# A change to a kernel

A Trainium2 kernel in Tile. Each change is traced through the code before it is run; then its result is given, and at the end why.

## The inputs

From the reference program:

~~~python
D_MODEL = 1024
BATCH = 1
SEQ = 1024
DEPTH = 1
CHUNK = 64
GMLP_BLOCK = 128
GMLP_GROUPS = 4
GMLP_WIDTH = D_MODEL
GMLP_GROUP_DIM = GMLP_WIDTH // GMLP_GROUPS
SB_HEADS = 16
SB_HEAD_DIM = 64
SB_WIDTH = SB_HEADS * SB_HEAD_DIM
SB_QBLOCK = 128
D_FF = 2816
N_BRANCHES = 2
D_IN = 2 * GMLP_WIDTH + 3 * SB_WIDTH + N_BRANCHES * D_MODEL
EPS = 1e-6
kernel_name = "hybrid_gmlp_stickbreaking_macaron_block"
_drawn_inputs = setup_inputs
def setup_inputs(seed: int = 0) -> dict:
    key = jax.random.key(seed)
    ks = jax.random.split(key, 24)
    f32 = jnp.float32
    def nrm(k, shape, fan_in):
        return jax.random.normal(k, shape, f32) * (fan_in ** -0.5)
    def gain(k, shape):
        return 1.0 + 0.05 * jax.random.normal(k, shape, f32)
    L = DEPTH
    return {
        "x": jax.random.normal(ks[0], (BATCH, SEQ, D_MODEL), f32),
        "ff1_norm": gain(ks[1], (L, D_MODEL)),
        "ff1_w_gate": nrm(ks[2], (L, D_MODEL, D_FF), D_MODEL),
        "ff1_w_up": nrm(ks[3], (L, D_MODEL, D_FF), D_MODEL),
        "ff1_w_down": nrm(ks[4], (L, D_FF, D_MODEL), D_FF),
        "mix_norm": gain(ks[5], (L, D_MODEL)),
        "w_in": nrm(ks[6], (L, D_MODEL, D_IN), D_MODEL),
        "b_gate": 0.05 * jax.random.normal(ks[7], (L, N_BRANCHES * D_MODEL), f32),
        "gmlp_ln_g": gain(ks[8], (L, GMLP_GROUPS, GMLP_GROUP_DIM)),
        "gmlp_ln_b": 0.05 * jax.random.normal(ks[9], (L, GMLP_GROUPS, GMLP_GROUP_DIM), f32),
        "gmlp_w_s": nrm(ks[10], (L, GMLP_GROUPS, GMLP_BLOCK, GMLP_BLOCK), GMLP_BLOCK),
        "gmlp_b_s": 1.0 + 0.1 * jax.random.normal(ks[11], (L, GMLP_GROUPS, GMLP_BLOCK), f32),
        "w_branch_a": nrm(ks[12], (L, GMLP_WIDTH, D_MODEL), GMLP_WIDTH),
        "w_branch_b": nrm(ks[13], (L, SB_WIDTH, D_MODEL), SB_WIDTH),
        "w_out": nrm(ks[14], (L, D_MODEL, D_MODEL), D_MODEL),
        "ff2_norm": gain(ks[15], (L, D_MODEL)),
        "ff2_w_gate": nrm(ks[16], (L, D_MODEL, D_FF), D_MODEL),
        "ff2_w_up": nrm(ks[17], (L, D_MODEL, D_FF), D_MODEL),
        "ff2_w_down": nrm(ks[18], (L, D_FF, D_MODEL), D_FF),
        "final_norm": gain(ks[19], (D_MODEL,)),
    }
def setup_inputs(seed=0):
    import zlib
    import numpy as np
    out = dict(_drawn_inputs(seed))
    spreads = {}
    factors = {'b_gate': 5.74, 'gmlp_ln_g': 4.546, 'gmlp_ln_b': 4.081, 'ff2_norm': 3.284}
    for name, (base, spread) in spreads.items():
        noise = np.random.default_rng([zlib.crc32(name.encode()), seed]).standard_normal(out[name].shape)
        drawn = base * np.exp(spread * noise) if base else spread * noise
        out[name] = __import__('jax').numpy.asarray(drawn.astype(out[name].dtype))
    for name, factor in factors.items():
        out[name] = (out[name] * factor).astype(out[name].dtype)
    return out
~~~

## The kernel

This version passes the check below. Parts that the changes do not touch are left out, as marked.

~~~python
from contextlib import ExitStack
import concourse.bass as bass
import concourse.tile as tile
from concourse import mybir
from concourse.masks import make_identity
F32 = mybir.dt.float32
F32R = mybir.dt.float32r
AF = mybir.ActivationFunctionType
ALU = mybir.AluOpType
PSUM = bass.MemoryType.PSUM
P = 128
S = 1024
D = 1024
DFF = 2816
NK = D // P
NT = S // P
HALF = 512
NHEAD = 16
HD = 64
EPS = 1e-6
XNF, XNB = 7, 5
GAT = 4
KPB, BTB, WTB, DVB = 3, 6, 3, 4
FCH = 2
C_U, C_V, C_Q, C_K, C_VV, C_GA, C_GB = 0, 1024, 2048, 3072, 4096, 5120, 6144
class Kernel:
    def __init__(self, ctx, tc, a, out):
        self.tc, self.nc, self.a, self.out, self.ctx = tc, tc.nc, a, out, ctx
        pool = lambda name, bufs, **k: ctx.enter_context(tc.tile_pool(name=name, bufs=bufs, **k))
        self.dram = pool("dram", 1, space=bass.MemoryType.DRAM)
        self.const = pool("const", 1)
        self.hp = pool("hp", 4)
        self.wp = pool("wp", 1, reuse_waits="tile")
    def mixer_psum(self, tag, name):
        bufs = {"p0": 3, "p1": 2, "p2": 2, "p3": 1}[tag]
        return self.ps.tile([P, HALF], F32, tag=tag, bufs=bufs, name=name)
    def load_w(self, src, a, b, early=False):
        nc = self.nc
        raw = self.wp.tile([P, 1024], F32, tag="raw", bufs=2, name="raw")
        nc.sync.dma_start(out=raw.rearrange("p (a b) -> p a b", a=a), in_=src)
        hi, lo = (self.wp.tile([P, 1024], F32R, tag="wf", bufs=6, name="wf") for _ in range(2))
        nc.scalar.copy(hi, raw)
        (nc.gpsimd if early else nc.vector).tensor_tensor(lo, raw, hi.bitcast(F32), op=ALU.subtract)
        return hi.rearrange("p (a b) -> p a b", a=a), lo.rearrange("p (a b) -> p a b", a=a)
    def load_cols(self, w, c0, kt0=0, nk=NK, n=P, early=False):
        src = w[kt0 * P:(kt0 + nk) * P, c0:c0 + n].rearrange("(k p) c -> p k c", p=P)
        return self.load_w(src, nk, n, early)
    def mm3(self, ps, lh, ll, rh, rl, first, last):
        mm = self.nc.tensor.matmul
        mm(ps, lhsT=lh, rhs=rh, start=first, stop=False)
        mm(ps, lhsT=lh, rhs=rl, start=False, stop=False)
        mm(ps, lhsT=ll, rhs=rh, start=False, stop=last)
    def split(self, hi, lo, src):
        self.nc.scalar.copy(hi, src)
        self.nc.vector.tensor_tensor(lo, src, hi.bitcast(F32), op=ALU.subtract)
    def proj_t(self, tag, wh, wl, half, rhs=None):
        ps = self.psum(tag, "pj")
        for k in range(NK):
            rh, rl = rhs(k, half) if rhs else (self.h[half][part][:, k, :] for part in range(2))
            self.mm3(ps, wh[:, k, :], wl[:, k, :], rh, rl, k == 0, k == NK - 1)
        return ps
    def proj_halves(self, *ws):
        ps = [self.psum("p0", "pj") for _ in ws]
        for q in range(2):
            qs = slice(q * 256, q * 256 + 256)
            for o, (wh, wl) in zip(ps, ws):
                for k in range(NK):
                    self.mm3(o[:, qs], wh[:, k, :], wl[:, k, :], *(self.h[0][part][:, k, qs] for part in range(2)), k == 0, k == NK - 1)
        return ps
    def utile(self, name, dt=F32, shape=(P, HALF)):
        return self.up.tile(list(shape), dt, tag="u", name=name)
    def gtile(self, name, dt=F32):
        return self.gp.tile([P, HALF], dt, tag="v", bufs=8, name=name)
    def rstd(self, x2, sq):
        nc = self.nc
        ss = self.np_.tile([P, 2], F32, tag="ss", bufs=2, name="ss")
        for i in range(2):
            nc.scalar.activation(sq, x2[i], AF.Square, accum_out=ss[:, i:i + 1])
        r = self.np_.tile([P, 2], F32, tag="rs", bufs=2, name="rs")
        nc.vector.tensor_scalar(r[:, 0:1], ss[:, 0:1], ss[:, 1:2], 1.0 / D, op0=ALU.add, op1=ALU.mult)
        nc.vector.tensor_scalar(r[:, 0:1], r[:, 0:1], EPS, None, op0=ALU.add)
        nc.gpsimd.tensor_tensor(r[:, 1:2], r[:, 0:1], self.neghalf, op=ALU.pow)
        return r[:, 1:2]
    def normed(self, x, gain, tiles, offload, sq=None):
        nc = self.nc
        far = [i for i in range(2) if i >= 2 - offload]
        for i in far:
            nc.gpsimd.tensor_tensor(tiles[i], x[i], gain[i], op=ALU.mult)
        r = self.rstd(x, sq if offload == 2 else tiles[0])
        for i in range(2):
            if i in far:
                nc.scalar.activation(tiles[i], tiles[i], AF.Copy, scale=r)
            else:
                nc.vector.scalar_tensor_tensor(tiles[i], x[i], r, gain[i], op0=ALU.mult, op1=ALU.mult)
    def gain(self, g):
        t = [self.utile("gain") for _ in range(2)]
        for i in range(2):
            self.nc.sync.dma_start(out=t[i], in_=g[i * HALF:(i + 1) * HALF].partition_broadcast(P))
        return t
    def new_h(self):
        return [[self.hp.tile([P, NK, HALF], F32R, tag="h", name=f"h{half}{part}") for part in range(2)] for half in range(2)]
    def norm_t(self, x, t, gain, h):
        half, c = t // 4, (t % 4) * P
        xns = [self.np_.tile([P, HALF], F32, tag="xn", bufs=XNF, name="xn") for _ in range(2)]
        self.normed(x, gain, xns, 1)
        def finish():
            for i, ps in enumerate(self.transposed(xns)):
                o = [h[half][part][:, i * 4:i * 4 + 4, c:c + P] for part in range(2)]
                self.split(o[0], o[1], ps.rearrange("p (k c) -> p k c", k=4))
        return finish
    def form(self, pool, tag, bufs, src, sub=None):
        f = pool.tile([P, 2, HALF], F32R, tag=tag, bufs=bufs, name=tag)
        self.nc.scalar.copy(f[:, 0, :], src)
        (sub or self.nc.vector.tensor_tensor)(f[:, 1, :], src, f[:, 0, :].bitcast(F32), op=ALU.subtract)
        return f
    def sums(self, tile, a11, a12, a21, a22):
        tt = self.nc.vector.tensor_tensor
        s1, s2, s3, s4 = (tile() for _ in range(4))
        tt(s1, a21, a22, op=ALU.add)
        tt(s2, s1, a11, op=ALU.subtract)
        tt(s3, a11, a21, op=ALU.subtract)
        tt(s4, a12, s2, op=ALU.subtract)
        return s1, s2, s3, s4
    def mm3f(self, ps, lh, ll, rh, rl, first, last):
        mm = self.nc.tensor.matmul
        mm(ps, lhsT=lh, rhs=rh, start=first, stop=False, skip_group_check=True)
        mm(ps, lhsT=lh, rhs=rl, start=False, stop=False, skip_group_check=True)
        mm(ps, lhsT=ll, rhs=rh, start=False, stop=last, skip_group_check=True)
    def transposed(self, xn):
        ps = []
        for i in range(2):
            p = self.psum("p2", "nt")
            for k in range(4):
                self.nc.tensor.transpose(p[:, k * P:(k + 1) * P], xn[i][:, k * P:(k + 1) * P], self.ident)
            ps.append(p)
        return ps
    def put(self, form, t, src, sub):
        c = (t % 4) * P
        hi, lo = form[:, :, 0, c:c + P], form[:, :, 1, c:c + P]
        r3 = src.rearrange("p (k c) -> p k c", k=4)
        self.nc.scalar.copy(hi, r3)
        sub(lo, r3, hi.bitcast(F32), op=ALU.subtract)
    def first_forms(self):
        return {n: self.hp.tile([P, 4, 2, HALF], F32R, tag="h", name=n) for n in ("B11", "B21", "T1", "T2")}
    def held(self, T, name, t):
        return T[name][:, :, 0, (t % 4) * P:(t % 4 + 1) * P].bitcast(F32)
    def lo_forms(self, t, xn, T):
        for name, hold, n in zip(("B11", "B21"), ("T1", "T2"), self.transposed(xn)):
            self.put(T[name], t, n, self.nc.vector.tensor_tensor)
            c = (t % 4) * P
            hi, lo = (T[name][:, :, part, c:c + P].bitcast(F32) for part in range(2))
            self.nc.gpsimd.tensor_tensor(self.held(T, hold, t).bitcast(F32R), hi, lo, op=ALU.add)
    def hi_forms(self, t, xn, T, tmp):
        tt, pt = self.nc.vector.tensor_tensor, self.nc.gpsimd.tensor_tensor
        n = self.transposed(xn)
        b11, b21 = self.held(T, "T1", t), self.held(T, "T2", t)
        r3 = lambda y: y.rearrange("p (k c) -> p k c", k=4)
        t1, t2, t3, t4 = (tmp("t", 4) for _ in range(4))
        tt(r3(t1), r3(n[0]), b11, op=ALU.subtract)
        tt(t2, n[1], t1, op=ALU.subtract)
        self.put(T["B22"], t, n[1], tt)
        tt(r3(t3), r3(t2), b11, op=ALU.subtract)
        self.put(T["T1"], t, t1, tt)
        tt(r3(t4), r3(t2), b21, op=ALU.subtract)
        self.put(T["T2"], t, t2, tt)
        self.put(T["T4"], t, t4, pt)
        self.put(T["T3"], t, t3, tt)
    def ffn(self, xsrc, gain_src, wg, wu, wd, before, after, T=None):
        nc, tc, tt = self.nc, self.tc, self.nc.vector.tensor_tensor
        nff, nj, nhead = DFF // P, DFF // P // 2, 4
        ready = T is not None
        scratch = {n: self.dram.tile([nj * P, D], F32, name=f"{self.stage}_{n}") for n in ("a11a12", "s2s1", "s3s4", "a22t4", "t2t1", "t3")}
        def dst(n, j, i=None):
            cs = slice(0, D) if i is None else slice(i * HALF, (i + 1) * HALF)
            return scratch[n][j * P:(j + 1) * P, cs]
        cut = lambda y: [y[:, i * HALF:(i + 1) * HALF] for i in range(2)]
        with ExitStack() as outer:
            fps = outer.enter_context(tc.tile_pool(name="fps", bufs=8, space=PSUM, reuse_waits="tile"))
            self.psum = lambda tag, name: fps.tile([P, HALF], F32, tag="ps", name=name)
            bp = outer.enter_context(tc.tile_pool(name="bp", bufs=1, reuse_waits="tile"))
            count = {"raw": 0, "wf": 0}
            def rawt():
                count["raw"] += 1
                own = count["raw"] % 2 == 0
                return (bp if own else self.wp).tile([P, D], F32, tag="raw", bufs=2, name="raw")
            def wform(src, sub=None):
                count["wf"] += 1
                own = count["wf"] % 4 == 0
                return self.form(bp if own else self.wp, "wf", 2 if own else 6, src, sub)
            with tc.tile_pool(name="tp", bufs=3, reuse_waits="tile") as tp, tc.tile_pool(name="pg", bufs=1, reuse_waits="tile") as pg:
                T = T or self.first_forms()
                T.update({n: tp.tile([P, 4, 2, HALF], F32R, tag="h", name=n) for n in ("T3", "T4", "B22")})
                def weights(w, f):
                    r = rawt()
                    nc.sync.dma_start(out=r.rearrange("p (k c) -> p k c", k=NK), in_=w[:, f * P:(f + 1) * P].rearrange("(k p) c -> p k c", p=P))
                    return cut(r)
                def passes(ps, f, right, first, last=True, cs=slice(0, HALF)):
                    for k in range(4):
                        ks = slice(k * P, (k + 1) * P)
                        self.mm3f(ps[:, cs], f[:, 0, ks], f[:, 1, ks], T[right][:, k, 0, cs], T[right][:, k, 1, cs], first and k == 0, last and k == 3)
                def product(ps, src, right, first, last=True):
                    passes(ps, wform(src), right, first, last)
                def head(f, sub=None):
                    gate = weights(wg, f)
                    return [gate, [wform(g, sub) for g in gate], self.psum("ps", "pb"), None]
                def head_part(h, cs=slice(0, HALF)):
                    first = cs.start == 0
                    h[3] = h[3] or self.psum("ps", "pa")
                    passes(h[2], h[1][0], "B11", first, True, cs)
                    passes(h[3], h[1][1], "B21", first, True, cs)
                def head_end(h):
                    gate, _, b, a = h
                    glo = pg.tile([P, HALF], F32, tag="glo", bufs=4, name="glo")
                    nc.scalar.copy(glo, b)
                    tt(glo, a, glo, op=ALU.add)
                    return gate, b, glo
                with tc.tile_pool(name="pre", bufs=1, reuse_waits="tile") as pre, tc.manual_schedule(engines={mybir.EngineType.PE, mybir.EngineType.SP}):
                    tmp = lambda tag, bufs: pre.tile([P, HALF], F32, tag=tag, bufs=bufs, name=tag)
                    self.np_ = pre
                    gain = pre.tile([P, D], F32, tag="gain", name="gain")
                    x, heads = {}, {}
                    def load(t):
                        x[t] = pre.tile([P, D], F32, tag="xr", bufs=3, name="xr")
                        nc.sync.dma_start(out=x[t], in_=xsrc[t * P:(t + 1) * P, :])
                    def norm(t):
                        xn = [tmp("xn", 4) for _ in range(2)]
                        self.normed(cut(x[t]), cut(gain), xn, 1 if t < 4 else 2, tmp("sq", 1) if t >= 4 else None)
                        return xn
                    pool = nc.gpsimd.tensor_tensor
                    q = [slice(i * 256, (i + 1) * 256) for i in range(2)]
                    full = lambda f: heads.update({f: head_end(heads[f])})
                    if ready:
                        heads[0], heads[1] = head(0, pool), head(1, pool)
                        nc.sync.dma_start(out=gain, in_=gain_src.partition_broadcast(P))
                        for t in (4, 5, 6):
                            load(t)
                        work = {4: 0, 5: 1, 6: 2, 7: 3}
                    else:
                        load(0)
                        nc.sync.dma_start(out=gain, in_=gain_src.partition_broadcast(P))
                        load(1), load(2)
                        heads[0] = head(0, pool)
                        load(3)
                        heads[1] = head(1, pool)
                        self.lo_forms(0, norm(0), T)
                        self.lo_forms(1, norm(1), T)
                        head_part(heads[0], q[0])
                        load(4)
                        self.lo_forms(2, norm(2), T)
                        head_part(heads[1], q[0])
                        load(5)
                        self.lo_forms(3, norm(3), T)
                        load(6)
                        for f in range(2):
                            head_part(heads[f], q[1])
                            full(f)
                        work = {5: 2, 6: 3}
                    for t in range(4, NT):
                        xn = norm(t)
                        if t in work:
                            f = work[t]
                            if f not in heads:
                                heads[f] = head(f, pool)
                            head_part(heads[f])
                            full(f)
                        if t == 4:
                            load(7)
                        self.hi_forms(t, xn, T, tmp)
                with tc.tile_pool(name="pa", bufs=1, reuse_waits="tile") as pa:
                    tile = lambda tag, bufs: pa.tile([P, HALF], F32, tag=tag, bufs=bufs, name=tag)
                    def gated(g, u):
                        s = tile("gs", 2)
                        nc.scalar.activation(s, g, AF.Sigmoid)
                        nc.vector.scalar_tensor_tensor(s, g, 0.5, s, op0=ALU.mult, op1=ALU.mult)
                        tt(u, u, s, op=ALU.mult)
                        return u
                    def tail(f, gate, b, glo):
                        a11, a12 = weights(wg, f) if f < nhead else gate
                        a21, a22 = weights(wu, f)
                        s1, s2, s3, s4 = self.sums(lambda: tile("ws", 3), a11, a12, a21, a22)
                        product(b, s2, "T2", False)
                        w = tile("pe", 3)
                        nc.scalar.copy(w, b)
                        d = self.psum("ps", "pd")
                        product(d, s1, "T1", True)
                        product(b, s3, "T3", False)
                        v = tile("pe", 3)
                        nc.scalar.copy(v, b)
                        e = self.psum("ps", "pe")
                        product(e, a22, "T4", True)
                        uhi, ulo = tile("act", 5), tile("act", 5)
                        tt(uhi, d, v, op=ALU.add)
                        product(d, s4, "B22", False)
                        tt(ulo, v, e, op=ALU.subtract)
                        lo = gated(glo, ulo)
                        tt(w, d, w, op=ALU.add)
                        return lo, gated(w, uhi)
                    def pairs():
                        return [pa.tile([P, D], F32, tag="as", bufs=3, name="as") for _ in range(2)]
                    def left_sums(j, a11, a12, a21, a22):
                        s21, s34 = pairs()
                        self.sums(iter((s21[:, HALF:], s21[:, :HALF], s34[:, :HALF], s34[:, HALF:])).__next__, a11, a12, a21, a22)
                        for n, i, y in (("a11a12", 0, a11), ("a11a12", 1, a12), ("a22t4", 0, a22), ("s2s1", None, s21), ("s3s4", None, s34)):
                            nc.sync.dma_start(out=dst(n, j, i), in_=y)
                    def right_sums(j):
                        r = [rawt() for _ in range(2)]
                        for i in range(2):
                            nc.sync.dma_start(out=r[i], in_=wd[(2 * j + i) * P:(2 * j + i + 1) * P, :])
                        (b11, b12), (b21, b22) = cut(r[0]), cut(r[1])
                        t21, t34 = pairs()
                        (t2, t1), (t3, t4) = cut(t21), cut(t34)
                        tt(t1, b12, b11, op=ALU.subtract)
                        tt(t2, b22, t1, op=ALU.subtract)
                        tt(t3, b22, b12, op=ALU.subtract)
                        tt(t4, t2, b21, op=ALU.subtract)
                        for n, i, y in (("t2t1", None, t21), ("t3", 0, t3), ("a22t4", 1, t4)):
                            nc.sync.dma_start(out=dst(n, j, i), in_=y)
                    for f in range(nff):
                        if f not in heads:
                            heads[f] = head(f)
                            head_part(heads[f])
# ... lines 322 to 328 left out
            with tc.tile_pool(name="pb", bufs=1, reuse_waits="tile") as pb:
                self.np_ = pb
                x = [pb.tile([P, D], F32, tag="x", bufs=NT, name="x") for _ in range(NT)]
                xh = lambda t, i: x[t][:, i * HALF:(i + 1) * HALF]
                def pair(src):
                    r = rawt() if len(src) == 1 else pb.tile([P, D], F32, tag="rw", bufs=3, name="rw")
                    for i, y in enumerate(src):
                        o = r if len(src) == 1 else r[:, i * HALF:(i + 1) * HALF]
                        nc.sync.dma_start(out=o if len(y.shape) == 2 else o.rearrange("p (r c) -> p r c", r=2), in_=y)
                    return cut(r)
                def pform(j, src):
                    return wform(src) if j % 2 == 0 else self.form(pb, "pf", 8, src)
                def step(fl, fr, bank, t, first, last):
                    ts = slice(t * P, (t + 1) * P)
                    self.mm3f(bank, fl[:, 0, ts], fl[:, 1, ts], fr[:, 0, :], fr[:, 1, :], first, last)
                banks = lambda: [self.psum("ps", "pd") for _ in range(4)]
                def two(left, right, A, B, fresh):
                    for j in range(nj):
                        (la, lb), (ra, rb) = pair(left(j)), pair(right(j))
                        fs = [pform(j, y) for y in (la, ra, lb, rb)]
                        for t in range(4):
                            step(fs[0], fs[1], A[t], t, j == 0 and "A" in fresh, j == nj - 1)
                            step(fs[2], fs[3], B[t], t, j == 0 and "B" in fresh, j == nj - 1)
                A, B = banks(), banks()
# ... lines 353 to 359 left out
                B = banks()
# ... lines 361 to 366 left out
                gain = pb.tile([P, D], F32, tag="gain", name="gain")
# ... lines 368 to 371 left out
                def late(n, src):
                    return self.form(pb, "pf", 8, src) if n < 8 else self.form(bp, "wf", 2, src)
                def last(js, ts, load=True):
                    for j in js:
                        if load:
                            fs[j] = [late((j - 6) * 2 + i, y) if j >= 6 else wform(y) for i, y in enumerate(pair([dst("a22t4", j)]))]
                        for t in ts:
                            step(*fs[j], A[t], t, j == 0, j == nj - 1)
# ... lines 380 to 397 left out
    def piece(self, x, act, wds, t, i, tags):
        c = (t % 4) * P
        ps = self.psum(tags[t % 2], "pd")
        for k in range(FCH):
            ah, al = act[k]
            self.mm3(ps, ah[:, c:c + P], al[:, c:c + P], wds[i][0][:, k, :], wds[i][1][:, k, :], k == 0, k == FCH - 1)
        self.nc.vector.tensor_tensor(x[t][i], ps, x[t][i], op=ALU.add)
    def attention(self, ap, ydram):
        nc, w_in = self.nc, self.a["w_in"][0]
        def proj_v(quad):
            units = [self.load_cols(w_in, C_VV + quad * 256, kt0, 4, 256) for kt0 in (0, 4)]
            vt = []
            for t in range(NT):
# ... lines 411 to 419 left out
                v = pool.tile([P, 4, 2, HD], F32R, tag="v", bufs=8, name="v")
# ... lines 421 to 423 left out
        def proj_qk(pair):
            lo, hi = slice(0, HD), slice(HD, P)
            kl = [ap.tile([P, S], F32R, tag="kl", bufs=3, name="kl") for _ in range(2)]
            q = [ap.tile([P, S], F32R, tag="q", bufs=3, name="q") for _ in range(2)]
            kh = [ap.tile([P, S], F32R, tag="kh", bufs=3, name="kh") for _ in range(2)]
# ... lines 429 to 443 left out
        def head(hd, q, kh, kl, vt):
            hq, e = hd % 4, hd % 2
            own = slice(e * HD, e * HD + HD)
            other = slice(HD - e * HD, P - e * HD)
            for c in range(4):
                if c % 2 == 0:
                    av = self.psum("p3", "av")
                wts = []
                for b in (2 * c, 2 * c + 1):
                    kend = (b + 1) * P
                    kp = ap.tile([P, S], F32, tag="kp", bufs=KPB, name="kp")
                    bts = []
                    for s0 in range(0, kend, HALF):
                        n = min(HALF, kend - s0)
                        z = self.psum("p0", "z")
                        nc.tensor.matmul(z[:, :n], lhsT=q[:, b * P:(b + 1) * P], rhs=kh[:, s0:s0 + n], start=True, stop=False)
                        nc.tensor.matmul(z[:, :n], lhsT=q[:, b * P:(b + 1) * P], rhs=kl[:, s0:s0 + n], start=False, stop=True)
                        bt = ap.tile([P, HALF], F32, tag="bt", bufs=BTB, name="bt")
                        nc.scalar.activation(kp[:, s0:s0 + n], z[:, :n], AF.Sigmoid, scale=-(HD ** -0.5))
                        nc.scalar.activation(bt[:, :n], z[:, :n], AF.Sigmoid, scale=HD ** -0.5)
                        bts.append(bt)
                    dk = kp[:, b * P:kend]
                    db = bts[-1][:, (b % 4) * P:(b % 4 + 1) * P]
                    for d, fill in ((dk, 1.0), (db, 0.0)):
                        nc.gpsimd.affine_select(d, d, pattern=[[-1, P]], compare_op=ALU.is_gt, fill=fill, base=0, channel_multiplier=1)
                    rev = kp[:, 0:kend][:, ::-1]
                    nc.vector.tensor_tensor_scan(rev, rev, rev, 1.0, op0=ALU.mult, op1=ALU.bypass)
                    for i, bt in enumerate(bts):
                        n = min(HALF, kend - 1 - i * HALF)
                        eng = nc.vector if i == 1 and b >= DVB else nc.gpsimd
                        eng.tensor_tensor(bt[:, :n], bt[:, :n], kp[:, i * HALF + 1:i * HALF + 1 + n], op=ALU.mult)
                    wts.append(bts)
                ac = (c % 2) * 256
                for j0 in range(0, 2 * c + 2, 2):
                    diag = j0 == 2 * c
                    n = 384 if diag else 512
                    tr = self.psum("p2", "tr")
                    for jj in range(2):
                        j = j0 + jj
                        for bb in range(2):
                            if diag and jj == 1 and bb == 0:
                                continue
                            o = jj * 256 + bb * P - (P if diag and jj == 1 else 0)
                            nc.tensor.transpose(tr[:, o:o + P], wts[bb][j // 4][:, (j % 4) * P:(j % 4 + 1) * P], self.ident)
                    wt = ap.tile([P, 2, HALF], F32R, tag="wt", bufs=WTB, name="wt")
                    self.split(wt[:, 0, :n], wt[:, 1, :n], tr[:, :n])
                    for jj in range(2):
                        lhs = vt[j0 + jj][:, hq].rearrange("p t d -> p (t d)")
                        o0 = P if diag and jj == 1 else 0
                        for part in range(2):
                            nc.tensor.matmul(
                                av[:, ac + o0:ac + 256], lhsT=lhs, rhs=wt[:, part, jj * 256:jj * 256 + 256 - o0],
                                start=j0 + jj + part == 0, stop=diag and jj == 1 and part == 1,
                            )
                if c % 2 == 1:
                    cs = slice((c // 2) * HALF, (c // 2 + 1) * HALF)
                    y = ap.tile([P, HALF], F32, tag="y", bufs=1, name="y")
                    nc.scalar.copy(y[own, :], av[other, :])
                    nc.vector.tensor_tensor(y[own, :], av[own, :], y[own, :], op=ALU.add)
                    nc.sync.dma_start(out=ydram[hd * HD:(hd + 1) * HD, cs], in_=y[own, :])
# ... lines 504 to 514 left out
    def gmlp(self, bs):
        nc, a, w_in = self.nc, self.a, self.a["w_in"][0]
        def uv_part(g):
# ... lines 518 to 522 left out
            for b in range(NT):
# ... lines 524 to 531 left out
                vg = self.np_.tile([P, 256], F32, tag="xn", bufs=XNB, name="vg")
                nc.scalar.activation(vg, ps[:, :256], AF.Gelu)
                st = self.np_.tile([P, 6], F32, tag="st", bufs=2, name="st")
                nc.vector.bn_stats(st, vg)
                mv = self.np_.tile([P, 4], F32, tag="mv", bufs=2, name="mv")
# ... lines 537 to 547 left out
        def u_part(g, i, ut):
            wh, wl = self.load_cols(w_in, C_U + g * 256 + i * P)
            for half in range(2):
                ps = self.proj_t("p0", wh, wl, half)
                ut[i, half] = self.utile("ut")
                nc.scalar.activation(ut[i, half], ps, AF.Gelu)
        def mixing(g):
            raw = self.np_.tile([P, P], F32, tag="xn", bufs=XNB, name="wsraw")
            nc.sync.dma_start(out=raw, in_=a["gmlp_w_s"][0, g])
            ps = self.psum("p2", "wst")
            nc.tensor.transpose(ps[:, :P], raw, self.ident)
            wt = self.utile("wm", F32R, (P, 2, P))
            self.split(wt[:, 0, :], wt[:, 1, :], ps[:, :P])
            nc.vector.memset(wt[64:P, :, 0:64].bitcast(F32), 0.0)
            return wt
        pa = {}
        for g in range(4):
            wm = mixing(g)
            vl, ut = uv_part(g)
            ya = {}
            for half in range(2):
                for i in range(2):
                    ps = self.psum("p2", "sm")
                    for b in range(4):
                        vh, vlo = (vl[half * 4 + b][:, part, i * P:(i + 1) * P] for part in range(2))
                        self.mm3(ps[:, b * P:(b + 1) * P], vh, vlo, wm[:, 0, :], wm[:, 1, :], True, True)
                    pv = ps.rearrange("p (b t) -> p b t", b=4)
                    nc.vector.tensor_tensor(pv, pv, bs[:, g:g + 1, :].broadcast_to([P, 4, P]), op=ALU.add)
                    nc.vector.tensor_tensor(ps, ps, ut[i, half], op=ALU.mult)
                    ya[i, half] = self.utile("yah", F32R), self.utile("yal", F32R)
                    self.split(*ya[i, half], ps)
            for c in range(2):
                wh, wl = self.load_cols(a["w_branch_a"][0], c * HALF, 2 * g, 2, HALF)
                for d in range(4 * c, 4 * c + 4):
                    ds = slice((d - 4 * c) * P, (d - 4 * c + 1) * P)
                    for half in range(2):
                        ps = self.psum("p0", "pa")
                        for i in range(2):
                            self.mm3(ps, wh[:, i, ds], wl[:, i, ds], *ya[i, half], i == 0, i == 1)
                        if g == 0:
                            pa[d, half] = self.utile("pa")
                            nc.vector.tensor_copy(pa[d, half], ps)
                        else:
                            nc.vector.tensor_tensor(pa[d, half], ps, pa[d, half], op=ALU.add)
        return pa
    def run(self):
        nc, tc, a, ctx = self.nc, self.tc, self.a, self.ctx
        self.ident = self.const.tile([P, P], F32, name="ident")
        make_identity(nc, self.ident)
        self.neghalf = self.const.tile([P, 1], F32, name="neghalf")
        nc.vector.memset(self.neghalf, -0.5)
        bgate = self.const.tile([P, 16], F32, name="bgate")
        xmid = self.dram.tile([S, D], F32, name="xmid")
        xres = self.dram.tile([S, D], F32, name="xres")
        ydram = self.dram.tile([D, S], F32, name="ydram")
        w_in = a["w_in"][0]
        self.stage = "f1"
        hm = self.new_h()
        def after(t, x, gain):
            for i in range(2):
                nc.sync.dma_start(out=xmid[t * P:(t + 1) * P, i * HALF:(i + 1) * HALF], in_=x[i])
            return self.norm_t(x, t, gain, hm)
        self.ffn(a["x"][0], a["ff1_norm"][0], a["ff1_w_gate"][0], a["ff1_w_up"][0], a["ff1_w_down"][0], a["mix_norm"][0], after)
        self.h = hm
        with ExitStack() as mixer:
            pool = lambda name, bufs, **k: mixer.enter_context(tc.tile_pool(name=name, bufs=bufs, reuse_waits="tile", **k))
            self.gp, self.ps = pool("gp", 8), pool("ps", 2, space=PSUM)
            self.psum = self.mixer_psum
            T = self.mixer(xmid, xres, ydram, bgate)
        self.stage = "f2"
        def after3(t, x, gain):
            xo = [self.np_.tile([P, HALF], F32, tag="xn", bufs=XNF, name="xo") for _ in range(2)]
            self.normed(x, gain, xo, 1)
            for i in range(2):
                nc.sync.dma_start(out=self.out[0, t * P:(t + 1) * P, i * HALF:(i + 1) * HALF], in_=xo[i])
        self.ffn(xres, a["ff2_norm"][0], a["ff2_w_gate"][0], a["ff2_w_up"][0], a["ff2_w_down"][0], a["final_norm"], after3, T)
    def mixer(self, xmid, xres, ydram, bgate):
        nc, tc, a = self.nc, self.tc, self.a
        w_in = a["w_in"][0]
        nc.sync.dma_start(out=bgate, in_=a["b_gate"][0].rearrange("(c p) -> p c", p=P))
        with tc.tile_pool(name="attn", bufs=2, reuse_waits="tile") as ap:
            self.attention(ap, ydram)
        with tc.tile_pool(name="u2", bufs=42, reuse_waits="tile") as self.up, tc.tile_pool(name="np2", bufs=3, reuse_waits="tile") as self.np_:
            def gate(col, row, d, tag="p0", early=False):
                gh, gl = self.load_cols(w_in, col + d * P)
                out = []
                for half in range(2):
                    ps = self.proj_t(tag, gh, gl, half)
                    out.append(self.gtile("gate") if early else self.utile("gate"))
                    nc.scalar.activation(out[half], ps, AF.Sigmoid, bias=bgate[:, row + d:row + d + 1])
                return out
            ga = {d: gate(C_GA, 0, d, "p1", True) for d in range(GAT)}
            bs = self.utile("bs", F32, (P, 4, P))
            nc.sync.dma_start(out=bs.rearrange("p g t -> p (g t)"), in_=a["gmlp_b_s"][0].rearrange("g t -> (g t)").partition_broadcast(P))
            ma = self.gmlp(bs)
            for d in range(NK):
                g = ga.pop(d) if d in ga else gate(C_GA, 0, d, "p1", True)
                for half in range(2):
                    nc.vector.tensor_tensor(ma[d, half], ma[d, half], g[half], op=ALU.mult)
            gb = {}
            yb = [[], None]
            def load_y(k, half, hi, lo):
                raw = self.np_.tile([P, HALF], F32, tag="xn", bufs=XNB, name="yraw")
                nc.sync.dma_start(out=raw, in_=ydram[k * P:(k + 1) * P, half * HALF:(half + 1) * HALF])
                self.split(hi, lo, raw)
            for d in range(NK):
                gb[d, 0], gb[d, 1] = gate(C_GB, NK, d, "p0", d < NK // 2)
                yb[0].append((self.utile("ybh", F32R), self.utile("ybl", F32R)))
                load_y(d, 0, *yb[0][d])
            yb[1] = [self.hp.tile([P, NK, HALF], F32R, tag="h", name=f"yb{part}") for part in range(2)]
            for k in range(NK):
                load_y(k, 1, *(yb[1][part][:, k, :] for part in range(2)))
            yrhs = lambda k, half: yb[0][k] if half == 0 else (yb[1][part][:, k, :] for part in range(2))
            m = {}
            for d in range(NK):
                wh, wl = self.load_cols(a["w_branch_b"][0], d * P)
                for half in range(2):
                    ps = self.proj_t("p0", wh, wl, half, yrhs)
                    nc.vector.tensor_tensor(ps, ps, gb[d, half], op=ALU.mult)
                    nc.vector.tensor_tensor(ps, ps, ma[d, half], op=ALU.add)
                    mh, ml = self.utile("mh", F32R), (self.gtile if d < NK // 2 else self.utile)("ml", F32R)
                    self.split(mh, ml, ps)
                    m[d, half] = mh, ml
            x = [[None, None] for _ in range(NT)]
            for t in range(NT):
                for i in range(2):
                    x[t][i] = self.utile("x")
                    nc.sync.dma_start(out=x[t][i], in_=xmid[t * P:(t + 1) * P, i * HALF:(i + 1) * HALF])
            gain = self.gain(a["ff2_norm"][0])
            T = self.first_forms()
            xn = {}
            def after2(t):
                for i in range(2):
                    nc.sync.dma_start(out=xres[t * P:(t + 1) * P, i * HALF:(i + 1) * HALF], in_=x[t][i])
                if t < 4:
                    xn[t] = [self.utile("xn") for _ in range(2)]
                    self.normed(x[t], gain, xn[t], 1)
            with tc.manual_schedule(engines={mybir.EngineType.PE}):
                for half in range(2):
                    for c0 in range(0, NK, FCH):
                        wds = [self.load_cols(a["w_out"][0], i * HALF, c0, FCH, HALF) for i in range(2)]
                        ts = range(4 * half, 4 * half + 4)
                        act = [m[c0 + k, half] for k in range(FCH)]
                        if c0 + FCH < NK:
                            for i in range(2):
                                for n, t in enumerate(ts):
                                    self.piece(x, act, wds, t, i, ("p0", "p1"))
                                    if half == 1 and c0 == 0 and n % 2:
                                        self.lo_forms(2 * i + n // 2, xn[2 * i + n // 2], T)
                        else:
                            for t in ts:
                                for i in range(2):
# ... lines 700 to 702 left out
_INS = [
# ... lines 704 to 707 left out
def kernel(**inputs):
    import numpy as np
    import concourse.bacc as bacc
    from concourse.bass_utils import run_bass_kernel_spmd
    nc = bacc.Bacc("TRN2", target_bir_lowering=False, num_devices=1)
    arrays, args = {}, {}
    for name in _INS:
        v = np.ascontiguousarray(inputs[name])
        arrays[f"in_{name}_dram"] = v
        args[name] = nc.dram_tensor(f"in_{name}_dram", v.shape, mybir.dt.from_np(v.dtype), kind="ExternalInput").ap()
    out = nc.dram_tensor("out_dram", (1, S, D), F32, kind="ExternalOutput").ap()
    with tile.TileContext(nc, schedule_with_timeline_sim=True) as tc, ExitStack() as ctx:
        Kernel(ctx, tc, args, out).run()
    r = run_bass_kernel_spmd(nc, [arrays], core_ids=[0])
    return r.results[0]["out_dram"]
~~~

## The check

Each version is built for the chip and then run in the instruction-level simulator with its race detector on. The run must end, and the outputs must be finite and agree with the reference within bounds. A version can fail by a data race, a semaphore race, a deadlock, NaN or inf, wrong values, a read of memory that it has not written, or a refusal by the build. The simulator fills memory that was never written with NaN and refuses most reads of bytes that still belong to an earlier tile. Tile gives a tile its slot at its first write; tiles of one tag take their slots in the order in which the code first writes them, while other ready work may be reordered; a deadlock over slots is found when the kernel is built.

## Change 1, to the kernel above

~~~diff
--- before.py
+++ after.py
@@ -81,17 +81,12 @@
         nc.vector.tensor_scalar(r[:, 0:1], r[:, 0:1], EPS, None, op0=ALU.add)
         nc.gpsimd.tensor_tensor(r[:, 1:2], r[:, 0:1], self.neghalf, op=ALU.pow)
         return r[:, 1:2]
-    def normed(self, x, gain, tiles, offload, sq=None):
+    def normed(self, x, gain, tiles):
         nc = self.nc
-        far = [i for i in range(2) if i >= 2 - offload]
-        for i in far:
-            nc.gpsimd.tensor_tensor(tiles[i], x[i], gain[i], op=ALU.mult)
-        r = self.rstd(x, sq if offload == 2 else tiles[0])
-        for i in range(2):
-            if i in far:
-                nc.scalar.activation(tiles[i], tiles[i], AF.Copy, scale=r)
-            else:
-                nc.vector.scalar_tensor_tensor(tiles[i], x[i], r, gain[i], op0=ALU.mult, op1=ALU.mult)
+        nc.gpsimd.tensor_tensor(tiles[1], x[1], gain[1], op=ALU.mult)
+        r = self.rstd(x, tiles[0])
+        nc.vector.scalar_tensor_tensor(tiles[0], x[0], r, gain[0], op0=ALU.mult, op1=ALU.mult)
+        nc.scalar.activation(tiles[1], tiles[1], AF.Copy, scale=r)
     def gain(self, g):
         t = [self.utile("gain") for _ in range(2)]
         for i in range(2):
@@ -102,7 +97,7 @@
     def norm_t(self, x, t, gain, h):
         half, c = t // 4, (t % 4) * P
         xns = [self.np_.tile([P, HALF], F32, tag="xn", bufs=XNF, name="xn") for _ in range(2)]
-        self.normed(x, gain, xns, 1)
+        self.normed(x, gain, xns)
         def finish():
             for i, ps in enumerate(self.transposed(xns)):
                 o = [h[half][part][:, i * 4:i * 4 + 4, c:c + P] for part in range(2)]
@@ -128,10 +123,10 @@
         mm(ps, lhsT=ll, rhs=rh, start=False, stop=last, skip_group_check=True)
     def transposed(self, xn):
         ps = []
-        for i in range(2):
+        for x in xn:
             p = self.psum("p2", "nt")
             for k in range(4):
-                self.nc.tensor.transpose(p[:, k * P:(k + 1) * P], xn[i][:, k * P:(k + 1) * P], self.ident)
+                self.nc.tensor.transpose(p[:, k * P:(k + 1) * P], x[:, k * P:(k + 1) * P], self.ident)
             ps.append(p)
         return ps
     def put(self, form, t, src, sub):
@@ -141,30 +136,31 @@
         self.nc.scalar.copy(hi, r3)
         sub(lo, r3, hi.bitcast(F32), op=ALU.subtract)
     def first_forms(self):
-        return {n: self.hp.tile([P, 4, 2, HALF], F32R, tag="h", name=n) for n in ("B11", "B21", "T1", "T2")}
-    def held(self, T, name, t):
-        return T[name][:, :, 0, (t % 4) * P:(t % 4 + 1) * P].bitcast(F32)
+        return {n: self.hp.tile([P, 4, 2, HALF], F32R, tag="h", name=n) for n in ("B11", "B21")}
     def lo_forms(self, t, xn, T):
-        for name, hold, n in zip(("B11", "B21"), ("T1", "T2"), self.transposed(xn)):
+        for name, n in zip(("B11", "B21"), self.transposed(xn)):
             self.put(T[name], t, n, self.nc.vector.tensor_tensor)
-            c = (t % 4) * P
-            hi, lo = (T[name][:, :, part, c:c + P].bitcast(F32) for part in range(2))
-            self.nc.gpsimd.tensor_tensor(self.held(T, hold, t).bitcast(F32R), hi, lo, op=ALU.add)
+    def plus(self, ps, sign, form, t):
+        c = (t % 4) * P
+        for part in range(2):
+            self.nc.tensor.matmul(ps, lhsT=self.unit[sign], rhs=form[:, :, part, c:c + P], start=False, stop=True, skip_group_check=True)
     def hi_forms(self, t, xn, T, tmp):
-        tt, pt = self.nc.vector.tensor_tensor, self.nc.gpsimd.tensor_tensor
-        n = self.transposed(xn)
-        b11, b21 = self.held(T, "T1", t), self.held(T, "T2", t)
-        r3 = lambda y: y.rearrange("p (k c) -> p k c", k=4)
-        t1, t2, t3, t4 = (tmp("t", 4) for _ in range(4))
-        tt(r3(t1), r3(n[0]), b11, op=ALU.subtract)
-        tt(t2, n[1], t1, op=ALU.subtract)
-        self.put(T["B22"], t, n[1], tt)
-        tt(r3(t3), r3(t2), b11, op=ALU.subtract)
-        self.put(T["T1"], t, t1, tt)
-        tt(r3(t4), r3(t2), b21, op=ALU.subtract)
-        self.put(T["T2"], t, t2, tt)
-        self.put(T["T4"], t, t4, pt)
-        self.put(T["T3"], t, t3, tt)
+        tt = self.nc.vector.tensor_tensor
+        diff = tmp("diff", 2)
+        self.nc.gpsimd.tensor_tensor(diff, xn[1], xn[0], op=ALU.subtract)
+        b12, b22 = self.transposed(xn)
+        d = self.transposed([diff])[0]
+        self.put(T["B22"], t, b22, tt)
+        self.put(T["T3"], t, d, tt)
+        def second():
+            self.plus(b12, -1, T["B11"], t)
+            self.put(T["T1"], t, b12, tt)
+            self.plus(d, 1, T["B11"], t)
+            self.put(T["T2"], t, d, tt)
+        def third():
+            self.plus(d, -1, T["B21"], t)
+            self.put(T["T4"], t, d, tt)
+        return second, third
     def ffn(self, xsrc, gain_src, wg, wu, wd, before, after, T=None):
         nc, tc, tt = self.nc, self.tc, self.nc.vector.tensor_tensor
         nff, nj, nhead = DFF // P, DFF // P // 2, 4
@@ -189,7 +185,8 @@
                 return self.form(bp if own else self.wp, "wf", 2 if own else 6, src, sub)
             with tc.tile_pool(name="tp", bufs=3, reuse_waits="tile") as tp, tc.tile_pool(name="pg", bufs=1, reuse_waits="tile") as pg:
                 T = T or self.first_forms()
-                T.update({n: tp.tile([P, 4, 2, HALF], F32R, tag="h", name=n) for n in ("T3", "T4", "B22")})
+                for i, n in enumerate(("T2", "T1", "T3", "T4", "B22")):
+                    T[n] = (self.hp if i < 2 else tp).tile([P, 4, 2, HALF], F32R, tag="h", name=n)
                 def weights(w, f):
                     r = rawt()
                     nc.sync.dma_start(out=r.rearrange("p (k c) -> p k c", k=NK), in_=w[:, f * P:(f + 1) * P].rearrange("(k p) c -> p k c", p=P))
@@ -202,12 +199,13 @@
                     passes(ps, wform(src), right, first, last)
                 def head(f, sub=None):
                     gate = weights(wg, f)
-                    return [gate, [wform(g, sub) for g in gate], self.psum("ps", "pb"), None]
-                def head_part(h, cs=slice(0, HALF)):
+                    return [gate, [wform(g, sub) for g in gate], None, None]
+                def head_part(h, cs=slice(0, HALF), which=(2, 3)):
                     first = cs.start == 0
-                    h[3] = h[3] or self.psum("ps", "pa")
-                    passes(h[2], h[1][0], "B11", first, True, cs)
-                    passes(h[3], h[1][1], "B21", first, True, cs)
+                    for n, right in ((2, "B11"), (3, "B21")):
+                        if n in which:
+                            h[n] = h[n] or self.psum("ps", "pba"[n - 2:n])
+                            passes(h[n], h[1][n - 2], right, first, True, cs)
                 def head_end(h):
                     gate, _, b, a = h
                     glo = pg.tile([P, HALF], F32, tag="glo", bufs=4, name="glo")
@@ -224,7 +222,7 @@
                         nc.sync.dma_start(out=x[t], in_=xsrc[t * P:(t + 1) * P, :])
                     def norm(t):
                         xn = [tmp("xn", 4) for _ in range(2)]
-                        self.normed(cut(x[t]), cut(gain), xn, 1 if t < 4 else 2, tmp("sq", 1) if t >= 4 else None)
+                        self.normed(cut(x[t]), cut(gain), xn)
                         return xn
                     pool = nc.gpsimd.tensor_tensor
                     q = [slice(i * 256, (i + 1) * 256) for i in range(2)]
@@ -254,18 +252,26 @@
                         for f in range(2):
                             head_part(heads[f], q[1])
                             full(f)
-                        work = {5: 2, 6: 3}
+                        work = {4: 2, 5: 3}
                     for t in range(4, NT):
+                        f = work.get(t)
+                        if f is not None and f not in heads:
+                            heads[f] = head(f, pool)
                         xn = norm(t)
-                        if t in work:
-                            f = work[t]
-                            if f not in heads:
-                                heads[f] = head(f, pool)
-                            head_part(heads[f])
-                            full(f)
+                        if ready:
+                            head_part(heads[f], which=(2,))
+                        second, third = self.hi_forms(t, xn, T, tmp)
                         if t == 4:
                             load(7)
-                        self.hi_forms(t, xn, T, tmp)
+                        if f is not None:
+                            head_part(heads[f], which=(3,) if ready else (2,))
+                            if ready:
+                                full(f)
+                        second()
+                        if f is not None and not ready:
+                            head_part(heads[f], which=(3,))
+                            full(f)
+                        third()
                 with tc.tile_pool(name="pa", bufs=1, reuse_waits="tile") as pa:
                     tile = lambda tag, bufs: pa.tile([P, HALF], F32, tag=tag, bufs=bufs, name=tag)
                     def gated(g, u):
@@ -594,6 +600,9 @@
         nc, tc, a, ctx = self.nc, self.tc, self.a, self.ctx
         self.ident = self.const.tile([P, P], F32, name="ident")
         make_identity(nc, self.ident)
+        self.unit = {sign: self.const.tile([P, P], F32R, name="unit") for sign in (1, -1)}
+        for sign, u in self.unit.items():
+            nc.vector.tensor_scalar(u, self.ident, float(sign), None, op0=ALU.mult)
         self.neghalf = self.const.tile([P, 1], F32, name="neghalf")
         nc.vector.memset(self.neghalf, -0.5)
         bgate = self.const.tile([P, 16], F32, name="bgate")
@@ -617,7 +626,7 @@
         self.stage = "f2"
         def after3(t, x, gain):
             xo = [self.np_.tile([P, HALF], F32, tag="xn", bufs=XNF, name="xo") for _ in range(2)]
-            self.normed(x, gain, xo, 1)
+            self.normed(x, gain, xo)
             for i in range(2):
                 nc.sync.dma_start(out=self.out[0, t * P:(t + 1) * P, i * HALF:(i + 1) * HALF], in_=xo[i])
         self.ffn(xres, a["ff2_norm"][0], a["ff2_w_gate"][0], a["ff2_w_up"][0], a["ff2_w_down"][0], a["final_norm"], after3, T)
@@ -681,7 +690,7 @@
                     nc.sync.dma_start(out=xres[t * P:(t + 1) * P, i * HALF:(i + 1) * HALF], in_=x[t][i])
                 if t < 4:
                     xn[t] = [self.utile("xn") for _ in range(2)]
-                    self.normed(x[t], gain, xn[t], 1)
+                    self.normed(x[t], gain, xn[t])
             with tc.manual_schedule(engines={mybir.EngineType.PE}):
                 for half in range(2):
                     for c0 in range(0, NK, FCH):
~~~

### Trace

1. The hunks in order.
 - `normed` loses `offload` and `sq`. Half 1 goes GpSimd then ScalarE, half 0 goes through VectorE.
 - `norm_t`, `after2` and `after3` call the shorter form.
 - `transposed` iterates over a list of any length.
 - `first_forms` makes only B11 and B21. `held` is gone, and `lo_forms` loses its GpSimd add.
 - `plus` is new: two matmuls with `start=False` onto a PSUM bank, stationary `self.unit[sign]`.
 - `hi_forms` uses three banks (b12, b22, d), a `diff` tile, and returns `second` and `third`.
 - T2 and T1 are taken from `hp` (tag "h"), and T3, T4, B22 from `tp`.
 - `head` and `head_part` allocate banks late; the t loop is reordered and `work` becomes {4: 2, 5: 3} when not ready.
 - `run` makes two F32R tiles named "unit" in `self.const` and writes them on VectorE.

2. `normed`. tiles[1] is written by GpSimd, `rstd` uses tiles[0] as scratch for Square, then tiles[0] is overwritten with the scaled result, and `activation(tiles[1], tiles[1], AF.Copy, scale=r)` finishes half 1. This is exactly the old path with offload 1. In the tail loop it replaces offload 2, and no reader of `sq` remains. Closed.

3. hp slots. `hp` has 4 buffers under tag "h". In ffn one the tiles first written are B11 and B21 (`lo_forms`), then T1 and T2 (`second`); the `hm` tiles are written later, in `after`. That is four live at once. In ffn two, B11 and B21 are written late in the mixer and T1, T2 in ffn. By then the two `yb` tiles and the `h` tiles have had their last readers in program order. The count of 4 fits.

4. `tp` has 3 buffers for T3, T4, B22. All three are written before `tail` reads them: B22 and T3 inside `hi_forms`, T4 in `third`. Closed.

5. PSUM banks, 8 under tag "ps". Ready, t=7: heads 0 to 2 hold b banks (their a banks end with `tt(glo, a, glo)`), b3 makes 4, b12, b22 and d make 7, a3 makes 8. Not ready, t=5: b0 to b2 plus b3 is 4, the three transposed banks make 7 (b22 falls free after its `put`), and a3 comes after `put` T1 frees b12. At t=6 and 7 there are 4 + 3. It fits.

6. Index check in the t loop. When ready, `work` = {4: 0, 5: 1, 6: 2, 7: 3}, so `f` is never None at `head_part(heads[f], which=(2,))`. When not ready, t=6 and 7 give None and the guarded lines skip. `"pba"[n - 2:n]` gives "pb" for n=2 and "ba" for n=3, which is only a name; the tag is fixed as "ps" in `self.psum`. Closed.

7. The algebra. `diff` is xn[1] − xn[0], so d = b22 − b12, which is T3. `plus(b12, -1, B11)` intends b12 − b11 = T1. `plus(d, 1, B11)` intends b22 − b12 + b11 = T2. `plus(d, -1, B21)` intends T2 − b21 = T4. These agree with the old t1 to t4, if the matmuls add.

8. Do they add? Each bank is filled by `for k in range(4)` with a transpose into columns k·128 to k·128+127. `plus` then writes all 512 columns with `start=False`. The Trainium skill's PSUM page says a matmul with `first_mm` clears the written bits of the whole 2 KiB bank over the quadrants it writes, and describes four 128×128 transposes packed in one bank as each carrying that flag, harmless only because nothing accumulates. If these transposes carry it, after k=3 only columns 384 to 511 have their bits set. The part 0 matmul would then overwrite columns 0 to 383 with ±hi of B11 and add only in 384 to 511; part 1 adds onto that. T1 would be −b11 in three quarters of its columns, finite but wrong. The transpose's own start flag is not visible in the kernel, so this finding depends on that default, though the described usage makes it likely.

9. The unit tiles: `self.unit = {sign: self.const.tile([P, P], F32R, name="unit") for sign in (1, -1)}`. The pool is `self.const = pool("const", 1)`, with one buffer per tag. No tag is passed. Is the tag then unique per call? Tile's default tag comes from the variable or given name, and tiles with one tag share the pool's `bufs` slots. The passing code shows names separating slots: "ident", "neghalf" and "bgate" coexist in this pool of one buffer. Both units here carry the same name "unit", so they have one tag and one slot.

10. Follow the first writes. The loop `for sign, u in self.unit.items()` writes unit[1] first, and it takes the slot. The write of unit[-1] is second and needs the same slot, which is released only after every accessor of unit[1]. Those accessors include `plus(d, 1, T["B11"], t)` for t=4 to 7 in ffn one and again in ffn two. The pool outlives all of it.

11. Can unit[1] finish before unit[-1] is needed? In `second` for t=4 of ffn one, `plus(b12, -1, ...)` comes first and reads unit[-1]. It is traced inside `manual_schedule` over PE, so PE keeps that order, and `plus(d, 1, ...)` follows. PE therefore waits for unit[-1]; unit[-1] waits for the slot; the slot waits for PE's later reads of unit[1]. Even without the fixed PE order, T2 in ffn two needs unit[1] after ffn one has consumed unit[-1] results. The cycle does not depend on timing, and a cycle over slots is found while scheduling the build.

12. Remaining places, briefly. `unit` values ±1 are written as F32R by VectorE from the F32 `ident`, legal in SBUF and exact. The `matmul` pairs F32R with F32R. GpSimd's `diff` reads and writes SBUF only, and no GpSimd `put` from PSUM exists any more. The bank reads between `put(T["T3"], d)` and the following `plus` are ordered by Tile's same-bank tracking.

13. Ranking. Step 9's shared slot is met when the kernel is built, before any value is computed, and it is certain under the default tag rule. Step 8's overwrite would appear only in a run, as wrong values. The forecast is a deadlock over the single "unit" slot, with wrong values from the cleared written-bits as the second possibility if the two tiles were somehow given separate slots.

Verdict before the run: it deadlocks (chance of passing: 4 in 100).

### Result

The version deadlocked.

~~~text
DeadlockException: Deadlock detected!
Tile unit_72 (needed by I-74, InstTensorScalarPtr from kernel.py::605) is waiting for a slot of tag 'unit' (without tag= or offset=, a tile's tag is its name) of pool 'const' (bufs=1); all of that tag's slots are held by unit_71.
Tile raw_737 (needed by I-738, InstDMACopy from kernel.py::192) is waiting for a slot of tag 'raw' (without tag= or offset=, a tile's tag is its name) of pool 'wp' (bufs=2); all of that tag's slots are held by raw_618, raw_724.
Tile raw_739 (needed by I-740, InstDMACopy from kernel.py::192) is waiting for a slot of tag 'raw' (without tag= or offset=, a tile's tag is its name) of pool 'bp' (bufs=2); all of that tag's slots are held by raw_620, raw_725.
Tile xn_569 (needed by I-570, InstTensorTensor from kernel.py::86) is waiting for a slot of tag 'xn' (without tag= or offset=, a tile's tag is its name) of pool 'pre' (bufs=4); all of that tag's slots are held by xn_449, xn_450, xn_523, xn_524.
If the tiles on a line above must be live at the same time, raise bufs= for their tag or give some of them another tag.
  line 728, in kernel: with tile.TileContext(nc, schedule_with_timeline_sim=True) as tc, ExitStack() as ctx:
~~~

## Trying a fix

Steps 9 to 11 of the trace found this fault: unit_72 at line 605 is unit[-1], and unit_71, unit[1], holds the only slot of tag 'unit' in 'const'. The raw and xn lines likely follow from stalled TensorE. Both constants need slots together.

~~~diff
--- before.py
+++ after.py
@@ -601,5 +601,5 @@
         self.ident = self.const.tile([P, P], F32, name="ident")
         make_identity(nc, self.ident)
-        self.unit = {sign: self.const.tile([P, P], F32R, name="unit") for sign in (1, -1)}
+        self.unit = {sign: self.const.tile([P, P], F32R, tag="unit", bufs=2, name="unit") for sign in (1, -1)}
         for sign, u in self.unit.items():
             nc.vector.tensor_scalar(u, self.ident, float(sign), None, op0=ALU.mult)
~~~

Two slots let both constants be written at the start and live throughout, so the slot cycle is gone. The extra 512 bytes per partition seem to fit: the printed pools of the feed-forward tail come to 212576 of about 212992. The larger risk is step 8: if each transpose clears its whole bank's written-bits, `plus` overwrites three quarters of T1, T2 and T4, giving wrong values. That keeps the odds moderate. Chance of passing: 56 in 100.

The patched version gave wrong values.

~~~text
output 0 (1, 1024, 1024): relative error 1.117e+00 (under 2e-2 is asked for); farthest at (0, 784, 367): -3.2931957244873047 for 3.161240577697754
~~~

### A second try, on top of the first

The first try's fault is gone: the version builds and runs. A second fault that it hid now shows: relative error 1.117 against 2e-2, farthest -3.293 for 3.161. The message names no line; step 8 fits it. `transposed` fills each bank with four transposes. If each starts its own group, each clears the whole bank's written-bits, leaving only columns 384 to 511 set. The `start=False` matmuls of `plus`, which the change brought in, then overwrite 384 of 512 columns, spoiling T1, T2 and T4. A repair that keeps `plus` must leave all 512 bits set. Identity matmuls give the same transposes with explicit flags: only k = 0 starts, and later columns find clear bits, as `head_part` already relies on. Changing `transposed` covers both b12 and d.

~~~diff
--- before.py
+++ after.py
@@ -127,5 +127,5 @@
             p = self.psum("p2", "nt")
             for k in range(4):
-                self.nc.tensor.transpose(p[:, k * P:(k + 1) * P], x[:, k * P:(k + 1) * P], self.ident)
+                self.nc.tensor.matmul(p[:, k * P:(k + 1) * P], lhsT=x[:, k * P:(k + 1) * P], rhs=self.ident, start=k == 0, stop=True, skip_group_check=True)
             ps.append(p)
         return ps
~~~

With the start flag only on k = 0, all 512 columns have their bits set before `plus`, so both of its matmuls add and T1, T2 and T4 become the intended sums. The F32 identity product adds only zeros to each copied value, well inside 2e-2. No tile or bank is added. The remaining risks are a build refusal of the F32 matmul form and another cause of the wrong values; both seem small. Chance of passing: 85 in 100.

The patched version passed the check.

The second run bears out step 8: one line changed, and wrong values became a pass, though it replaced transposes and set flags together. The patched version was not run on a chip. The patch cures both faults. It gives up the transpose call for all callers of `transposed`, also `norm_t` and `lo_forms`, which accumulate nothing. In the first forecast, "`plus` overwrites three quarters of T1, T2 and T4" errs on T4: there `plus` adds to the already wrong T2.

## Why change 1 failed

The rule that decides the deadlock is the one that the message prints: without `tag=` or `offset=`, a tile's tag is its name. Before the change the tiles of `const` had different names, so its one buffer per tag was enough.

The runs showed a second fault. By the Trainium skill's PSUM page, a matmul that starts a group clears the written-bits of its whole bank over the quadrants it writes, and a matmul without that flag adds only where a bit is set. A bank that is filled in column parts over the same quadrants and then added to over all its columns by a matmul without that flag may therefore be started by its first part alone. Before the change nothing accumulated onto a bank of `transposed`: T1 to T4 were formed by `tensor_tensor` into the SBUF tiles `t1` to `t4`, so the bits did not matter.

On a chip. The build stops while the instructions are being ordered, so no program exists and nothing reaches a chip.

The trace in hindsight. The forecast was right. Steps 9 to 11 decided it.

In step 12, "no GpSimd `put` from PSUM exists any more" is false in its "any more". There was none before: `self.put(T["T4"], t, t4, pt)` read `t4`, an SBUF tile of `pre`.

Step 8 rested on the unseen default of `nc.tensor.transpose`, as it said. The runs fit it, but they do not separate a start flag from another effect of the transpose call. Step 13 was right to keep wrong values as what would follow once the slots were apart. Both patched versions built without a deadlock, as steps 3 to 5 expected.

To carry over. When a change creates several tiles in one pool, check whether they share a tag, which without `tag=` or `offset=` is the name, and whether that tag has a slot for each. If it has fewer, check whether a reader of an earlier tile must wait for a later one. When it adds matmuls with `start=False` onto a bank filled in parts, check that, between the filling of a part and the addition to it, no other part starts a group over the same quadrants.
